# Ordering of the vector engine's tile drain against the head-norm reads of the `up` buffer in the attention stage

A Trainium2 kernel in raw Bass, reviewed for correctness before it was run.

## The reference

~~~python
import jax, jax.numpy as jnp
from jax import lax
import numpy as np
D_MODEL = 2048
BATCH = 1
SEQ = 256
DEPTH = 2
GRID_W = 64
N_MIXERS = 2
NORM_EPS = 1e-6
SSM_EXPAND = 2
D_INNER = SSM_EXPAND * D_MODEL
SSM_HEAD_DIM = 64
SSM_HEADS = D_INNER // SSM_HEAD_DIM
SSM_GROUPS = 8
SSM_STATE = 128
SSM_CONV_W = 5
SSM_CHUNK = 128
CONV_DIM = D_INNER + 2 * SSM_GROUPS * SSM_STATE
SSM_IN_DIM = D_INNER + CONV_DIM + 2 * SSM_HEADS
ATT_HEAD_DIM = 128
ATT_HEADS = D_MODEL // ATT_HEAD_DIM
ATT_KV_HEADS = 4
ATT_REP = ATT_HEADS // ATT_KV_HEADS
ATT_Q_BLOCK = 128
ROPE_THETA = 10000.0
ROPE_AXIS_DIM = ATT_HEAD_DIM // 2
QKV_DIM = (ATT_HEADS + 2 * ATT_KV_HEADS) * ATT_HEAD_DIM
D_FF = 5632
FFN_CONV_W = 3
N_SSM_LAYERS = (DEPTH + 1) // N_MIXERS
N_ATT_LAYERS = DEPTH // N_MIXERS
kernel_name = "hybrid_ssd_axial_gqa_convffn_encoder"
def rms_norm(x, w):
    xf = x.astype(jnp.float32)
    y = xf * lax.rsqrt(jnp.mean(xf * xf, axis=-1, keepdims=True) + NORM_EPS)
    return (y * w.astype(jnp.float32)).astype(x.dtype)
def depthwise_conv_centred(x, w, b):
    pad = w.shape[0] // 2
    y = lax.conv_general_dilated(
        x, w[:, None, :].astype(x.dtype), window_strides=(1,), padding=[(pad, pad)],
        dimension_numbers=("NWC", "WIO", "NWC"), feature_group_count=x.shape[-1])
    return y + b.astype(x.dtype)
def segsum(a):
    t = a.shape[-1]
    cs = jnp.cumsum(a, axis=-1)
    diff = cs[..., :, None] - cs[..., None, :]
    mask = jnp.tril(jnp.ones((t, t), dtype=bool))
    return jnp.where(mask, diff, -jnp.inf)
def ssd_scan(x, dt, A, B, C):
    b, l, h, p = x.shape
    g, n = B.shape[2], B.shape[3]
    r = h // g
    T = SSM_CHUNK
    c = l // T
    xdt = (x * dt[..., None]).reshape(b, c, T, g, r, p)
    a = (dt * A).reshape(b, c, T, g, r).transpose(0, 3, 4, 1, 2)
    Bc = B.reshape(b, c, T, g, n)
    Cc = C.reshape(b, c, T, g, n)
    a_cum = jnp.cumsum(a, axis=-1)
    decay_in = jnp.exp(segsum(a))
    cb = jnp.einsum('bclgn,bcsgn->bcgls', Cc, Bc)
    y_diag = jnp.einsum('bcgls,bgrcls,bcsgrp->bclgrp', cb, decay_in, xdt)
    decay_states = jnp.exp(a_cum[..., -1:] - a_cum)
    states = jnp.einsum('bcsgn,bgrcs,bcsgrp->bcgrpn', Bc, decay_states, xdt)
    states = jnp.concatenate([jnp.zeros_like(states[:, :1]), states], axis=1)
    chunk_a = jnp.pad(a_cum[..., -1], ((0, 0), (0, 0), (0, 0), (1, 0)))
    chunk_decay = jnp.exp(segsum(chunk_a))
    new_states = jnp.einsum('bgrzc,bcgrpn->bzgrpn', chunk_decay, states)
    prev_states = new_states[:, :-1]
    y_off = jnp.einsum('bclgn,bcgrpn,bgrcl->bclgrp', Cc, prev_states, jnp.exp(a_cum))
    return (y_diag + y_off).reshape(b, l, h, p)
def ssd_mixer(hn, w_in, conv_w, conv_b, dt_bias, a_log, d_skip, norm_w, w_out):
    b, l, _ = hn.shape
    f32 = jnp.float32
    zxbcdt = hn @ w_in
    z, xbc, dt_raw = jnp.split(zxbcdt, [D_INNER, D_INNER + CONV_DIM], axis=-1)
    xbc = jax.nn.silu(depthwise_conv_centred(xbc, conv_w, conv_b))
    xs, Bm, Cm = jnp.split(xbc, [D_INNER, D_INNER + SSM_GROUPS * SSM_STATE], axis=-1)
    xs = xs.reshape(b, l, SSM_HEADS, SSM_HEAD_DIM).astype(f32)
    Bm = Bm.reshape(b, l, SSM_GROUPS, SSM_STATE).astype(f32)
    Cm = Cm.reshape(b, l, SSM_GROUPS, SSM_STATE).astype(f32)
    dt = jax.nn.softplus(dt_raw.astype(f32).reshape(b, l, 2, SSM_HEADS) + dt_bias.astype(f32))
    A = -jnp.exp(a_log.astype(f32))
    y_fwd = ssd_scan(xs, dt[:, :, 0], A[0], Bm, Cm)
    flip = lambda t: jnp.flip(t, axis=1)
    y_bwd = flip(ssd_scan(flip(xs), flip(dt[:, :, 1]), A[1], flip(Bm), flip(Cm)))
    y = y_fwd + y_bwd + xs * d_skip.astype(f32)[:, None]
    y = y.reshape(b, l, D_INNER) * jax.nn.silu(z.astype(f32))
    yg = y.reshape(b, l, SSM_GROUPS, D_INNER // SSM_GROUPS)
    yg = yg * lax.rsqrt(jnp.mean(yg * yg, axis=-1, keepdims=True) + NORM_EPS)
    y = yg.reshape(b, l, D_INNER) * norm_w.astype(f32)
    return y.astype(hn.dtype) @ w_out
def axial_rope_tables(l):
    rows = l // GRID_W
    row_id = jnp.repeat(jnp.arange(rows), GRID_W)
    col_id = jnp.arange(rows * GRID_W) % GRID_W
    half = ROPE_AXIS_DIM // 2
    inv_freq = ROPE_THETA ** (-jnp.arange(half, dtype=jnp.float32) / half)
    pos = jnp.stack([row_id, col_id], axis=-1).astype(jnp.float32)
    ang = pos[:, :, None] * inv_freq
    return jnp.cos(ang), jnp.sin(ang)
def apply_axial_rope(x, cos, sin):
    b, l, h, d = x.shape
    xr = x.reshape(b, l, h, 2, 2, d // 4)
    x1, x2 = xr[..., 0, :], xr[..., 1, :]
    c = cos[None, :, None]
    s = sin[None, :, None]
    out = jnp.stack([x1 * c - x2 * s, x2 * c + x1 * s], axis=-2)
    return out.reshape(b, l, h, d)
def head_rms_norm(x, w):
    xf = x.astype(jnp.float32)
    return xf * lax.rsqrt(jnp.mean(xf * xf, axis=-1, keepdims=True) + NORM_EPS) * w.astype(jnp.float32)
def gqa_mixer(hn, w_qkv, q_norm_w, k_norm_w, w_o, cos, sin):
    b, l, _ = hn.shape
    qkv = hn @ w_qkv
    q, k, v = jnp.split(qkv, [ATT_HEADS * ATT_HEAD_DIM, (ATT_HEADS + ATT_KV_HEADS) * ATT_HEAD_DIM], axis=-1)
    q = apply_axial_rope(head_rms_norm(q.reshape(b, l, ATT_HEADS, ATT_HEAD_DIM), q_norm_w), cos, sin)
    k = apply_axial_rope(head_rms_norm(k.reshape(b, l, ATT_KV_HEADS, ATT_HEAD_DIM), k_norm_w), cos, sin)
    v = v.reshape(b, l, ATT_KV_HEADS, ATT_HEAD_DIM)
    q = q * (ATT_HEAD_DIM ** -0.5)
    nblk = l // ATT_Q_BLOCK
    qb = q.reshape(b, nblk, ATT_Q_BLOCK, ATT_KV_HEADS, ATT_REP, ATT_HEAD_DIM).transpose(1, 0, 2, 3, 4, 5)
    def attend(q_blk):
        s = jnp.einsum('bqkrd,bskd->bkrqs', q_blk, k)
        p = jax.nn.softmax(s, axis=-1)
        return jnp.einsum('bkrqs,bskd->bqkrd', p.astype(v.dtype), v)
    o = lax.map(attend, qb)
    o = o.transpose(1, 0, 2, 3, 4, 5).reshape(b, l, ATT_HEADS * ATT_HEAD_DIM)
    return o.astype(hn.dtype) @ w_o
def conv_ffn(hn, w_up, conv_w, conv_b, w_down):
    u = depthwise_conv_centred(hn @ w_up, conv_w, conv_b)
    gate, val = jnp.split(u, 2, axis=-1)
    return (jax.nn.silu(gate) * val) @ w_down
def setup_inputs(seed: int = 0) -> dict:
    key = jax.random.key(seed)
    ks = jax.random.split(key, 20)
    f32 = jnp.float32
    nrm = lambda k, shape, scale: jax.random.normal(k, shape, f32) * scale
    dt0 = jnp.exp(jax.random.uniform(ks[6], (N_SSM_LAYERS, 2, SSM_HEADS), f32,
                                     jnp.log(1e-3), jnp.log(1e-1)))
    return {
        "x": nrm(ks[0], (BATCH, SEQ, D_MODEL), 1.0),
        "norm_mix_w": 1.0 + nrm(ks[1], (DEPTH, D_MODEL), 0.02),
        "norm_ffn_w": 1.0 + nrm(ks[2], (DEPTH, D_MODEL), 0.02),
        "ssm_w_in": nrm(ks[3], (N_SSM_LAYERS, D_MODEL, SSM_IN_DIM), D_MODEL ** -0.5),
        "ssm_conv_w": nrm(ks[4], (N_SSM_LAYERS, SSM_CONV_W, CONV_DIM), SSM_CONV_W ** -0.5),
        "ssm_conv_b": nrm(ks[5], (N_SSM_LAYERS, CONV_DIM), 0.02),
        "ssm_dt_bias": dt0 + jnp.log(-jnp.expm1(-dt0)),
        "ssm_a_log": jnp.log(jax.random.uniform(ks[7], (N_SSM_LAYERS, 2, SSM_HEADS), f32, 1.0, 16.0)),
        "ssm_d": 1.0 + nrm(ks[8], (N_SSM_LAYERS, SSM_HEADS), 0.02),
        "ssm_norm_w": 1.0 + nrm(ks[9], (N_SSM_LAYERS, D_INNER), 0.02),
        "ssm_w_out": nrm(ks[10], (N_SSM_LAYERS, D_INNER, D_MODEL), D_INNER ** -0.5),
        "att_w_qkv": nrm(ks[11], (N_ATT_LAYERS, D_MODEL, QKV_DIM), D_MODEL ** -0.5),
        "att_q_norm_w": 1.0 + nrm(ks[12], (N_ATT_LAYERS, ATT_HEAD_DIM), 0.02),
        "att_k_norm_w": 1.0 + nrm(ks[13], (N_ATT_LAYERS, ATT_HEAD_DIM), 0.02),
        "att_w_o": nrm(ks[14], (N_ATT_LAYERS, ATT_HEADS * ATT_HEAD_DIM, D_MODEL), D_MODEL ** -0.5),
        "ffn_w_up": nrm(ks[15], (DEPTH, D_MODEL, 2 * D_FF), D_MODEL ** -0.5),
        "ffn_conv_w": nrm(ks[16], (DEPTH, FFN_CONV_W, 2 * D_FF), FFN_CONV_W ** -0.5),
        "ffn_conv_b": nrm(ks[17], (DEPTH, 2 * D_FF), 0.02),
        "ffn_w_down": nrm(ks[18], (DEPTH, D_FF, D_MODEL), D_FF ** -0.5),
    }
def reference(x, norm_mix_w, norm_ffn_w, ssm_w_in, ssm_conv_w, ssm_conv_b, ssm_dt_bias, ssm_a_log,
              ssm_d, ssm_norm_w, ssm_w_out, att_w_qkv, att_q_norm_w, att_k_norm_w, att_w_o,
              ffn_w_up, ffn_conv_w, ffn_conv_b, ffn_w_down):
    l = x.shape[1]
    cos, sin = axial_rope_tables(l)
    h = x
    for i in range(DEPTH):
        hn = rms_norm(h, norm_mix_w[i])
        j = i // N_MIXERS
        if i % N_MIXERS == 0:
            mix = ssd_mixer(hn, ssm_w_in[j], ssm_conv_w[j], ssm_conv_b[j], ssm_dt_bias[j],
                            ssm_a_log[j], ssm_d[j], ssm_norm_w[j], ssm_w_out[j])
        else:
            mix = gqa_mixer(hn, att_w_qkv[j], att_q_norm_w[j], att_k_norm_w[j], att_w_o[j], cos, sin)
        h = h + mix
        h = h + conv_ffn(rms_norm(h, norm_ffn_w[i]), ffn_w_up[i], ffn_conv_w[i], ffn_conv_b[i], ffn_w_down[i])
    return h
_drawn_inputs = setup_inputs
def setup_inputs(seed=0):
    import zlib
    import numpy as np
    out = dict(_drawn_inputs(seed))
    spreads = {}
    factors = {'norm_ffn_w': 3.49,
     'ssm_d': 7.147,
     'ssm_norm_w': 3.477,
     'att_q_norm_w': 29.026,
     'att_k_norm_w': 24.814,
     'ffn_conv_b': 3.591}
    for name, (base, spread) in spreads.items():
        noise = np.random.default_rng([zlib.crc32(name.encode()), seed]).standard_normal(out[name].shape)
        drawn = base * np.exp(spread * noise) if base else spread * noise
        out[name] = __import__('jax').numpy.asarray(drawn.astype(out[name].dtype))
    for name, factor in factors.items():
        out[name] = (out[name] * factor).astype(out[name].dtype)
    return out
~~~

## The kernel before

This version failed with a data race:

~~~text
RaceCondition: Single-core race (core 0)
WRITE(up) without proper synchronization with prior op READ(up) which is DVE instruction #1960, but this WRITE is only synchronized with DVE instructions through #1959.
Prior Instruction I-5311 : DVE TensorScalarPtr wait:S[dve_step]>=437 out=[dt.float32@qn_set:[[512, 128], [1, 256]]] in=[dt.float32@up_set+262:[[520, 128], [1, 256]], dt.float32@par_set+1123:[[1124, 128], [1, 1]], dt.float32@rinv_set:[[256, 128], [1, 256]]] op0=AluOpType.mult reverse0=False op1=AluOpType.mult reverse1=False apply_transpose=False is_tensor_scalar_addr=False is_scalar_tensor_tensor=True is_tensor_tensor_scan=False negate_second_output=False  update:S[qn_ready]++1
Current Instruction I-5317 : DVE TensorTensor wait:S[low_ready]>=204 out=[dt.float32@up_set+262:[[520, 128], [1, 256]]] in=[dt.float32@bank1_set:[[512, 128], [1, 256]], dt.float32@low_set+256:[[512, 128], [1, 256]]] op=AluOpType.add  update:S[sum_ready]++1
~~~

Parts that the change does not touch are left out, as marked.

~~~python
from contextlib import ExitStack
import numpy as np
import concourse.bass as bass
from concourse import mybir
F32 = mybir.dt.float32
F32R = mybir.dt.float32r
ALU = mybir.AluOpType
ACT = mybir.ActivationFunctionType
AX_X = mybir.AxisListType.X
SSM_STEPS, ATT_STEPS, ATT_STEPS0 = 25, 18, 9
P = 128
T = 256
D = 2048
KD = D // P
EPS = 1e-6
GROUPS = 8
HPG = 8
D_INNER = 4096
KI = D_INNER // P
XPG = KI // GROUPS
SSM_TAPS = 5
GT = 2 + 2 * XPG
CONV_TILES = 2 + XPG
KV = 4
REP = 4
HD = 128
AT = 2 + REP
GRID_W = 64
ATT_ORDER = [0, 2, 3, 4, 5]
FF = 5632
PAIRS = FF // P
FFN_TAPS = 3
CHUNK = 8
RING = 4
LEAD = 3
# ... lines 36 to 38 left out
STAGES = [
    ("dt", 1, 1, KD), ("ssm", GT, GROUPS, KD), ("ssm_out", 2, KD // 2, KI),
    ("up0", 2, PAIRS, KD), ("down0", 2, KD // 2, PAIRS),
    ("att", AT, KV, KD), ("att_out", 2, KD // 2, KD),
    ("up1", 2, PAIRS, KD), ("down1", 2, KD // 2, PAIRS),
]
# ... lines 45 to 52 left out
STAGE, SIZES = plan()
PARAM_PARTS = [("norm_mix", 2 * KD), ("norm_ffn", 2 * KD), ("ssm_norm", KI), ("ssm_d", KI),
# ... lines 55 to 57 left out
PARAM = {}
PARAM_COLS = 0
# ... lines 60 to 62 left out
CW = CONV_TILES * (SSM_TAPS + 1)
FW = 2 * (FFN_TAPS + 1)
IDENT, CAUSAL, ONES, ANTI, ROT, COS, SIN = 0, 128, 256, 512, 768, 896, 1152
CONST_COLS = 1408
# ... lines 67 to 75 left out
def turns(eng, n, body, head=0, tail=0):
    for t in range(head):
        body(At(t, t))
    if n - tail - head > 1:
        with eng.Fori(head, n - tail) as i:
            body(At(head, i))
    else:
        for t in range(head, n - tail):
            body(At(t, t))
# ... lines 85 to 89 left out
class Steps:
    def __init__(self, eng, sem):
        self.eng, self.sem, self.base, self.n = eng, sem, 0, 0
    def enter(self, turn, per, first=None):
        if turn.first == 0:
            self.start = self.base + self.n
            self.off = 0 if first is None else first - per
        off = self.off if turn.first > 0 else 0
        self.base = turn.value * per + (self.start + off)
        self.n = 0
        self.want = per if turn.first > 0 or first is None else first
    def leave(self):
        assert self.n == self.want, f"a turn has {self.n} steps, not {self.want}"
# ... lines 103 to 107 left out
    def sync(self):
        if not isinstance(self.base, int) or self.base + self.n > 0:
            self.eng.wait_ge(self.sem, self.base + self.n)
def trunk(nc, a, out):
    with ExitStack() as ctx:
        def sem(name):
            return ctx.enter_context(nc.semaphore(name))
        def sb(scope, name, shape, dt=F32):
            return scope.enter_context(nc.sbuf_tensor(name, shape, dt))
# ... lines 117 to 167 left out
        bank = [ctx.enter_context(nc.psum_tensor(f"bank{n}", [P, 512], F32)) for n in range(8)]
# ... lines 169 to 210 left out
        yn_ready, yn_hi, yn_split = sem("yn_ready"), sem("yn_hi"), sem("yn_split")
        qsq_ready, qssq_ready, qrms_ready, qn_ready = sem("qsq_ready"), sem("qssq_ready"), sem("qrms_ready"), sem("qn_ready")
        rot_ready, cos_ready, rope_ready = sem("rot_ready"), sem("cos_ready"), sem("rope_ready")
        scores_ready, max_ready, exps_ready, p_ready = sem("scores_ready"), sem("max_ready"), sem("exps_ready"), sem("p_ready")
# ... lines 215 to 225 left out
        NORMS = ["norm_mix", "norm_ffn", "norm_mix", "norm_ffn"]
# ... lines 227 to 247 left out
        def _(pool):
# ... lines 249 to 264 left out
            def ssm_section(turn, u, prev, new=True):
                if new and u in (2, 4, 6, 8):
                    for k in (u - 2, u - 1):
                        hd = at(0, HPG, turn, k)
# ... lines 269 to 275 left out
                        pool.tensor_tensor(diagonal, diagonal, p.rearrange("p (n c) -> p n c", c=P),
                                           ALU.add).then_inc(mix_ready, 1)
                for j in {7: (1,), 9: (2,)}.get(u, ()) if new else ():
                    add_gated(turn, j)
                if u == 1 and prev:
                    add_gated(turn + -1, 3)
            def add_gated(g, j):
                e = at(0, XPG - 1, g, j - 1)
                done(pool, gsq_ready, at(0, XPG, g, j))
                if j > 1:
                    done(pool, gsq_added, e + -1)
                pool.tensor_tensor(gacc[:], sq[:, 0, :] if j == 1 else gacc[:], sq[:, j % 2, :],
                                   ALU.add).then_inc(gsq_added, 1)
            def att_section(turn, u, prev):
                w = u - 1 if u > 0 else AT - 1
                if w == 1 or (u == 0 and not prev):
                    return
                t = turn if u > 0 else turn + -1
                e = at(0, AT - 1, t, ATT_ORDER.index(w))
                done(pool, qn_ready, e)
                done(pool, rope_ready, e + -1)
                pool.tensor_tensor(qc[:], qn[:, w % 2, :], const_cols(COS, T), ALU.mult).then_inc(cos_ready, 1)
# ... lines 298 to 308 left out
            add_squares(2)
            turns(pool, KV, lambda t: [att_section(t, u, t.first > 0) for u in range(AT)], head=1)
            att_section(At(KV, KV), 0, True)
            add_squares(3)
        @block.scalar
        def _(act):
# ... lines 315 to 340 left out
            def stage(name, body, tail=1):
                st = STAGE[name]
                turns(act, st["steps"], lambda t: body(t, at(st["chunk"], st["chunks"], t), at(st["tile"], st["per"], t), st),
                      head=1 if name in ("ssm", "att") else 0, tail=tail)
            def residual(n, last=False):
                def body(turn, c, t, st):
                    m = len(st["cut"])
                    for k in range(2):
# ... lines 349 to 352 left out
                        if not last:
                            square(n, turn, k)
                        else:
                            e = at(3 * KD, 2, turn, k)
                            done(act, h_ready, e)
# ... lines 358 to 391 left out
            def ssm_evac(c, t, turn, u):
# ... lines 393 to 396 left out
                if u < CONV_TILES:
                    done(act, conv_ready, at(0, CONV_TILES, turn, u))
                    to = bc[:, u, :] if u < 2 else xc[:, u - 2, :]
                    act.activation(to, cv[:, (t + u).slot(2), :], ACT.Silu).then_inc(silu_ready, 1)
                else:
                    done(act, sum_ready, t + u)
                    act.activation(zs[:, u - CONV_TILES, :], up[:, (t + u).slot(2), pad:pad + T], ACT.Silu).then_inc(silu_ready, 1)
            def ssm_side(turn, u, prev, new=True):
                if new and u in (2, 4, 6, 8):
                    for k in (u - 2, u - 1):
                        done(act, exponent_ready, at(0, HPG, turn, k))
                        m, p = mix[:, k % 2, :], part[:, k % 2, :]
                        act.activation(m, m, ACT.Exp)
                        act.activation(p, p, ACT.Exp).then_inc(exp_ready, 1)
                if new and 3 <= u < 3 + XPG:
                    j = u - 3
                    done(act, xt_turned, at(0, XPG, turn, j))
                    act.copy(xt[:, j, :, :].rearrange("p a b -> p (a b)"), bank[3][:, 0:T]).then_inc(xt_ready, 1)
                for j in {6: (0,), 7: (1,), 9: (2,)}.get(u, ()) if new else ():
                    gated_square(turn, j)
                if prev:
# ... lines 418 to 428 left out
            def gated_square(g, j):
                e = at(0, XPG, g, j)
                done(act, gated_ready, e)
                done(act, gsq_added, at(0, XPG - 1, g, j - 2 if j >= 2 else -1))
                act.activation(sq[:, j % 2, :], zs[:, j, :], ACT.Square).then_inc(gsq_ready, 1)
            def ssm(turn, c, t, st):
# ... lines 435 to 437 left out
            def att_side(turn, u, prev, new=True):
                for lag, part_of in ((5, "o"), (4, "pt"), (3, "exp"), (1, "rms")):
                    w, g = (u - lag, turn) if u >= lag else (u - lag + AT, turn + -1)
                    if w == 1 or (g is turn and not new) or (g is not turn and not prev):
                        continue
                    q = at(0, REP, g, w - 2)
                    e = at(0, AT - 1, g, ATT_ORDER.index(w))
                    if part_of == "o" and w >= 2:
                        done(act, o_sum, q)
                        act.copy(o[:, ds(q.value), 0:T], bank[6][:, 0:T]).then_inc(o_hi, 1)
                    if part_of == "pt" and w >= 2:
                        done(act, pt_turned, q)
                        done(act, o_sum, q + -2)
                        act.copy(pt[:, w % 2, :], bank[5][:]).then_inc(pt_ready, 1)
                    if part_of == "exp" and w >= 2:
                        done(act, max_ready, q)
                        for i in range(2):
# ... lines 455 to 457 left out
                    if part_of == "rms":
                        done(act, qssq_ready, e)
                        act.activation(rms[:], bank[2][:, 0:T], ACT.Sqrt, bias=eps[:], scale=1.0 / HD).then_inc(qrms_ready, 1)
                if new and u == 5:
                    done(act, vt_turned, turn)
                    act.copy(vt.rearrange("p a b -> p (a b)"), bank[7][:, 0:T]).then_inc(vt_ready, 1)
            def att(turn, c, t, st):
                for u in range(AT):
                    split(c + (2 * u + LEAD))
                    split(c + (2 * u + 1 + LEAD))
# ... lines 468 to 501 left out
        def _(dve):
# ... lines 503 to 517 left out
            def convolve(t, w, taps):
# ... lines 519 to 522 left out
                for k in others:
# ... lines 524 to 526 left out
                    if k == others[-1]:
                        last.then_inc(conv_ready, 1)
                    else:
                        step.mark(last)
            def norm(n):
# ... lines 532 to 548 left out
            def stage(name, body, per_turn, first=None, tail=1):
                st = STAGE[name]
                def turn_of(t):
                    step.enter(t, per_turn, first)
                    body(t, at(st["chunk"], st["chunks"], t), at(st["tile"], st["per"], t), st)
                    step.leave()
                turns(dve, st["steps"], turn_of, head=1 if name in ("ssm", "att") else 0, tail=tail)
                step.end(st["steps"], per_turn)
            def residual(n):
# ... lines 558 to 572 left out
                    step.mark(dve.tensor_copy(fw[:], par[:, ds(turn.value * FW + (PARAM["ffn_conv"] + layer * PAIRS * FW), FW)]))
                    for k in range(2):
                        split(c + (2 * k + LEAD))
                        split(c + (2 * k + 1 + LEAD))
                        drain(t + k, middle(t + k))
                        if k == 0:
                            done(dve, gate_ready, pair + -1)
                        step.sync()
                        convolve(t + k, fw[:, k * (FFN_TAPS + 1):(k + 1) * (FFN_TAPS + 1)], FFN_TAPS)
                    done(dve, gate_ready, pair)
                    done(dve, ff_hi, pair + -1)
                    done(dve, ff_ready, pair + -1)
                    done(dve, conv_ready, at(GROUPS * CONV_TILES + layer * 2 * PAIRS, 2, turn, 1))
                    dve.tensor_tensor(prod[:], cv[:, (t + 1).slot(2), :], gate[:], ALU.mult).then_inc(prod_ready, 1)
                    done(dve, ff_hi, pair)
                    dve.tensor_tensor(ff[:, ds(turn.value), T:2 * T], prod[:], ff[:, ds(turn.value), 0:T].bitcast(F32),
                                      ALU.subtract).then_inc(ff_ready, 1)
                return body
            def dt_tables(c, t):
                split(c + LEAD)
                split(c + (1 + LEAD))
                w = mix.rearrange("p a (b c) -> p (a b) c", c=T)
                x, w1, w2, w3 = (w[:, k, :] for k in range(4))
                w4, one = part[:, 0, :], part[:, 1, :]
                half = P // 2
                def next_step(ins):
                    step.mark(ins)
                    step.sync()
                drain(t, x)
                next_step(dve.tensor_scalar(x, x, column("dt_bias", 0), None, ALU.add))
                dve.scalar_tensor_tensor(w1, x, -1.0, x, ALU.mult, ALU.min).then_inc(dt_u, 1)
                dve.wait_ge(dt_exp, 1)
                dve.tensor_scalar(w3, w2, 1.0, None, ALU.add).then_inc(dt_u, 1)
                dve.wait_ge(dt_log, 1)
                dve.wait_ge(dt_u, 2)
                next_step(dve.tensor_scalar(w3, w3, -1.0, None, ALU.add))
                next_step(dve.tensor_scalar(w4, w3, 0.0, None, ALU.is_equal))
                next_step(dve.tensor_tensor(w3, w3, w4, ALU.add))
                next_step(dve.tensor_tensor(w1, w1, w4, ALU.add))
                next_step(dve.reciprocal(w3, w3))
                next_step(dve.tensor_tensor(w1, w1, w3, ALU.mult))
                next_step(dve.tensor_tensor(w1, w1, w2, ALU.mult))
                next_step(dve.scalar_tensor_tensor(w4, x, 0.0, w1, ALU.max, ALU.add))
                dve.tensor_scalar(w1, w4, 2.0 ** -63, None, ALU.max).then_inc(dt_dt, 1)
                dve.wait_ge(dt_decay, 1)
                next_step(dve.tensor_scalar(dec[:, 1:2], dec[:, 0:1], -1.0, None, ALU.mult))
                next_step(dve.tensor_scalar(x, w4, dec[:, 1:2], None, ALU.mult))
                next_step(dve.memset(one, 1.0))
                next_step(dve.tensor_tensor_scan(w3, one, x, 0.0, ALU.mult, ALU.add))
                dve.tensor_tensor(w3[half:P, :], x[half:P, :], w3[half:P, :], ALU.subtract).then_inc(dt_rows, 1)
                dve.wait_ge(dt_rows, 1)
                dve.wait_ge(rows_hi, 1)
                dve.wait_ge(dt_lnd, 1)
                dve.tensor_tensor(one, w2, w3, ALU.subtract)
                dve.tensor_tensor(rows[:, T:2 * T], w3, rows[:, 0:T].bitcast(F32), ALU.subtract).then_inc(rows_ready, 1)
            def group_tables(turn):
                done(dve, exponent_ready, at(0, HPG, turn, -1))
                g = turn.value * HPG
                dve.tensor_copy(tabg[:], tab[:, :, :, ds(g, HPG)])
                dve.tensor_copy(sel[:], ident.rearrange("p (a b) -> p a b", a=2)[:, :, ds(g, HPG)])
                dve.tensor_copy(cw[:], par[:, ds(turn.value * CW + PARAM["ssm_conv"], CW)]).then_inc(group_ready, 1)
                done(dve, group_ready, turn)
            def ssm_section(turn, u, prev, new=True):
                last = turn + -1
                if new and u in (2, 4, 6, 8):
                    if u == 2:
                        done(dve, cb_ready, turn)
                        done(dve, mix_ready, at(0, HPG, turn, -1))
                        b = bank[2]
                        dve.tensor_tensor(cbm[:], b[:], const_cols(CAUSAL, 2 * T), ALU.mult)
                        dve.tensor_tensor(cbp.rearrange("p (n c) -> p n c", c=P), b.rearrange("p (n c) -> p n c", c=P)[:, 0::3, :],
                                          const_cols(ANTI, T).rearrange("p (n c) -> p n c", c=P), ALU.mult).then_inc(cbm_ready, 1)
                    done(dve, y_ready, at(0, XPG, turn, (u - 2) // 2 - 1))
                    for k in (u - 2, u - 1):
                        done(dve, decay_ready, at(0, HPG, turn, k))
                        m, p, b = mix[:, k % 2, :], part[:, k % 2, :], bank[4 + k % 2]
                        fwd, bwd = b[:, 0:T], b[:, T:2 * T]
                        for x, r, blk, way in ((m[:, 0:T], fwd, 0, 0), (p[:, P:T], fwd[:, P:T], 1, 0),
                                               (m[:, T:2 * T], bwd, 1, 1), (p[:, 0:P], bwd[:, 0:P], 0, 1)):
                            ins = dve.tensor_scalar(x, r, tabg[:, 2 + blk, way, k:k + 1], tabg[:, blk, way, k:k + 1],
                                                    ALU.add, ALU.min)
                        ins.then_inc(exponent_ready, 1)
                for j, g in {5: ((0, turn),), 7: ((1, turn),), 9: ((2, turn),), 1: ((3, last),)}.get(u, ()):
                    if g is turn and not new or g is last and not prev:
                        continue
                    e = at(0, XPG, g, j)
                    done(dve, y_ready, e)
                    for q in range(2):
                        rows_of = slice(q * P // 2, (q + 1) * P // 2)
                        ins = dve.scalar_tensor_tensor(xc[rows_of, j, :], xc[rows_of, j, :], par[rows_of, ds(e.value + PARAM["ssm_d"])],
                                                       bank[6][rows_of, q * T:(q + 1) * T], ALU.mult, ALU.add)
                    ins.then_inc(y_taken, 1)
                for j, g in {6: ((0, turn),), 7: ((1, turn),), 9: ((2, turn),), 1: ((3, last),)}.get(u, ()):
                    if g is turn and not new or g is last and not prev:
                        continue
                    e = at(0, XPG, g, j)
                    done(dve, y_taken, e)
                    done(dve, silu_ready, at(0, GT, g, CONV_TILES + j))
                    dve.tensor_tensor(zs[:, j, :], xc[:, j, :], zs[:, j, :], ALU.mult).then_inc(gated_ready, 1)
                if prev and u == 3:
                    done(dve, grms_ready, last)
                    step.mark(dve.reciprocal(rinv[:], rms[:]))
                    step.sync()
                if prev and u in (3, 5):
                    for j in (u - 3, u - 2):
                        e = at(0, XPG, last, j)
                        done(dve, gated_ready, e)
                        done(dve, yn_hi, e + -2)
                        done(dve, yn_split, e + -2)
                        dve.scalar_tensor_tensor(normed[:, j % 2, :], zs[:, j, :], column("ssm_norm", e.value), rinv[:],
                                                 ALU.mult, ALU.mult).then_inc(yn_ready, 1)
                    for j in (u - 3, u - 2):
                        e = at(0, XPG, last, j)
                        done(dve, yn_hi, e)
                        dve.tensor_tensor(y[:, ds(e.value), T:2 * T], normed[:, j % 2, :], y[:, ds(e.value), 0:T].bitcast(F32),
                                          ALU.subtract).then_inc(yn_split, 1)
            def ssm(turn, c, t, st):
                for u in range(GT):
                    if u == 0:
                        group_tables(turn)
                    split(c + (2 * u + LEAD))
                    split(c + (2 * u + 1 + LEAD))
                    done(dve, silu_ready, at(0, GT, turn, u - 2))
                    drain(t + u, middle(t + u))
                    if u < CONV_TILES:
                        convolve(t + u, cw[:, u * (SSM_TAPS + 1):(u + 1) * (SSM_TAPS + 1)], SSM_TAPS)
                    ssm_section(turn, u, turn.first > 0)
            def att_section(turn, u, prev, new=True):
                def lagged(lag):
                    w, g = (u - lag, turn) if u >= lag else (u - lag + AT, turn + -1)
                    if w == 1 or (g is turn and not new) or (g is not turn and not prev):
                        return None
                    return w, at(0, REP, g, w - 2), at(0, AT - 1, g, ATT_ORDER.index(w))
                if (x := lagged(3)) and x[0] >= 2:
                    w, q, e = x
                    done(dve, scores_ready, q)
                    done(dve, exps_ready, q + -1)
                    step.mark(dve.tensor_reduce(mx[:, 0:2], bank[4].rearrange("p (a b) -> p a b", a=2), AX_X, ALU.max))
                    step.sync()
                    dve.tensor_scalar(mx[:, 2:4], mx[:, 0:2], -HD ** -0.5, None, ALU.mult).then_inc(max_ready, 1)
                if (x := lagged(5)) and x[0] >= 2:
                    w, q, e = x
                    done(dve, o_hi, q)
                    dve.tensor_tensor(o[:, ds(q.value), T:2 * T], bank[6][:, 0:T], o[:, ds(q.value), 0:T].bitcast(F32),
                                      ALU.subtract).then_inc(o_ready, 1)
                if x := lagged(2):
                    w, q, e = x
                    done(dve, rot_ready, e)
                    step.mark(dve.tensor_tensor(qs[:], bank[3][:, 0:T], const_cols(SIN, T), ALU.mult))
                    step.sync()
                    done(dve, cos_ready, e)
                    if w == 0:
                        done(dve, scores_ready, q + 1)
                    dve.tensor_tensor(kr[:] if w == 0 else qr[:, w % 2, :], qc[:], qs[:], ALU.add).then_inc(rope_ready, 1)
                if x := lagged(1):
                    w, q, e = x
                    done(dve, qrms_ready, e)
                    step.mark(dve.reciprocal(rinv[:], rms[:]))
                    step.sync()
                    done(dve, rope_ready, e + -2)
                    t = at(STAGE["att"]["tile"], AT, turn if u >= 1 else turn + -1, w)
                    dve.scalar_tensor_tensor(qn[:, w % 2, :], middle(t), column("k_norm" if w == 0 else "q_norm", 0), rinv[:],
                                             ALU.mult, ALU.mult).then_inc(qn_ready, 1)
                if (x := lagged(3)) and x[0] >= 2:
                    w, q, e = x
                    done(dve, exps_ready, q)
                    step.mark(dve.reciprocal(mx[:, 6:8], mx[:, 4:6]))
                    step.sync()
                    for i in range(2):
                        ins = dve.tensor_scalar(pr[:, w % 2, i, :], pr[:, w % 2, i, :], mx[:, 6 + i:7 + i], None, ALU.mult)
                    ins.then_inc(p_ready, 1)
            def att(turn, c, t, st):
                for u in range(AT):
                    split(c + (2 * u + LEAD))
                    split(c + (2 * u + 1 + LEAD))
                    drain(t + u, vs[:] if u == 1 else middle(t + u))
                    att_section(turn, u, turn.first > 0)
            for c in range(LEAD):
                split(At(c, c))
            norm(0)
            dt_tables(At(0, 0), At(0, 0))
            dve.wait_ge(tab_ready, 1)
            stage("ssm", ssm, SSM_STEPS, SSM_STEPS - 1)
            for u in (1, 3, 5):
                ssm_section(At(GROUPS, GROUPS), u, True, new=False)
            stage("ssm_out", residual(1), 0)
            norm(1)
            stage("up0", ffn_up(0), 5)
            stage("down0", residual(2), 0)
            norm(2)
            stage("att", att, ATT_STEPS, ATT_STEPS0)
            for u in range(5):
                att_section(At(KV, KV), u, True, new=False)
            stage("att_out", residual(3), 0)
            norm(3)
            stage("up1", ffn_up(1), 5)
            stage("down1", residual(4), 0)
        @block.tensor
        def _(pe):
            pe.wait_ge(consts_in, 32)
            def project(c, t, cut, x, ready=None, chunks=None):
                done(pe, sum_ready, t + -2)
                to = bank[t.slot(2)]
                k = 0
                total = sum(cut)
                for n, size in enumerate(cut):
                    done(pe, lo_ready, c + n)
                    slot = (c + n).slot(RING)
                    for i in range(size):
                        if ready:
                            ready(k)
                        hi, lo = w_hi[:, slot, i * P:(i + 1) * P], w_lo[:, slot, i * P:(i + 1) * P]
                        wide = (to[:], hi, x[:, k, :])
                        slim = (to[:, 0:T], lo, x[:, k, 0:T])
                        if k < total - 1:
                            pe.matmul(*wide, start=k == 0, stop=False)
                            ins = pe.matmul(*slim, start=False, stop=False)
                        else:
                            pe.matmul(*slim, start=False, stop=False)
                            ins = pe.matmul(*wide, start=False, stop=True)
                        k += 1
                    ins.then_inc(chunk_used, 1)
                    if chunks and n in chunks:
                        chunks[n]()
            def norm_sum(n):
                pe.wait_ge(sq_added, (n + 1) * KD)
                pe.matmul(b_norm[:, 0:T], ones, acc[:], start=True, stop=True).then_inc(ssq_ready, 1)
            def stage(name, x, ready=None):
                st = STAGE[name]
                def body(turn):
                    c, t = at(st["chunk"], st["chunks"], turn), at(st["tile"], st["per"], turn)
                    for u in range(st["per"]):
                        first = u == 0 and turn.first == 0 and isinstance(turn.value, int)
                        project(c + u * len(st["cut"]), t + u, st["cut"], x, ready if first else None)
                turns(pe, st["steps"], body, head=1)
            def hn_tile(n):
                return lambda k: pe.wait_ge(hn_ready, n * KD + k + 1)
            def ff_tile(layer):
                return lambda k: pe.wait_ge(ff_ready, layer * PAIRS + k + 1)
            def turn_tables():
                pe.wait_ge(rows_ready, 1)
                for k, src in enumerate((mix[:, 1, 0:T], part[:, 1, :])):
                    for s in range(2):
                        ins = pe.transpose(bank[3][:, (2 * k + s) * P:(2 * k + s + 1) * P], src[:, s * P:(s + 1) * P], ident)
                ins.then_inc(tab_turned, 1)
            def y_of_pair(g, j):
                e = at(0, XPG, g, j)
                done(pe, xt_ready, e)
                done(pe, y_taken, e + -1)
                for q in range(2):
                    done(pe, mix_ready, at(0, HPG, g, 2 * j + q))
                    for s in range(2):
                        ins = pe.matmul(bank[6][:, q * T:(q + 1) * T], xt[:, j, s, :], mix[:, q, s * T:(s + 1) * T],
                                        start=s == 0, stop=s == 1)
                ins.then_inc(y_ready, 1)
            def group_sum(g):
                done(pe, gsq_added, at(0, XPG - 1, g, XPG - 2))
                pe.matmul(b_norm[:, 0:T], ones, gacc[:], start=True, stop=True).then_inc(gssq_ready, 1)
            def ssm_side(turn, u):
                if u in (1, 3, 5, 7):
                    if u == 1:
                        done(pe, group_ready, turn)
                    for k in (u - 1, u):
                        done(pe, exponent_ready, at(0, HPG, turn, k - 2))
                        for way in range(2):
                            to = bank[4 + k % 2][:, way * T:(way + 1) * T]
                            unit = sel[:, way, k:k + 1].broadcast_to([P, P])
                            pe.matmul(to, unit, rows[:, 0:T], start=True, stop=False)
                            ins = pe.matmul(to, unit, rows[:, T:2 * T], start=False, stop=True)
                        ins.then_inc(decay_ready, 1)
                if u == 2:
                    done(pe, silu_ready, at(0, GT, turn, 1))
                    for s in range(2):
                        ins = pe.matmul(bank[2][:, s * T:(s + 1) * T], bc[:, 0, s * P:(s + 1) * P], bc[:, 1, :], start=True, stop=True)
                    ins.then_inc(cb_ready, 1)
                if 3 <= u < 3 + XPG:
                    j = u - 3
                    done(pe, silu_ready, at(0, GT, turn, 2 + j))
                    done(pe, xt_ready, at(0, XPG, turn, j - 1))
                    for s in range(2):
                        ins = pe.transpose(bank[3][:, s * P:(s + 1) * P], xc[:, j, s * P:(s + 1) * P], ident)
                    ins.then_inc(xt_turned, 1)
                if u in (4, 6, 8):
                    y_of_pair(turn, (u - 4) // 2)
            def ssm(turn):
                st = STAGE["ssm"]
                c, t = at(st["chunk"], st["chunks"], turn), at(st["tile"], st["per"], turn)
                prev = turn.first > 0
                for u in range(GT):
                    project(c + 2 * u, t + u, st["cut"], hn)
                    if prev and u == 0:
                        y_of_pair(turn + -1, 3)
                    if prev and u == 2:
                        group_sum(turn + -1)
                    ssm_side(turn, u)
            def att_side(turn, u, prev, new=True):
                def lagged(lag):
                    w, g = (u - lag, turn) if u >= lag else (u - lag + AT, turn + -1)
                    if w == 1 or (g is turn and not new) or (g is not turn and not prev):
                        return None
                    return w, at(0, REP, g, w - 2), at(0, AT - 1, g, ATT_ORDER.index(w))
                if (x := lagged(5)) and x[0] >= 2:
                    w, q, e = x
                    done(pe, pt_ready, q)
                    done(pe, vt_ready, turn + -1 if u < 5 else turn)
                    done(pe, o_ready, q + -1)
                    for s in range(2):
                        ins = pe.matmul(bank[6][:, 0:T], vt[:, s, :], pt[:, w % 2, s * T:(s + 1) * T], start=s == 0, stop=s == 1)
                    ins.then_inc(o_sum, 1)
                if (x := lagged(4)) and x[0] >= 2:
                    w, q, e = x
                    done(pe, p_ready, q)
                    done(pe, pt_ready, q + -1)
                    for s in range(2):
                        for i in range(2):
                            ins = pe.transpose(bank[5][:, s * T + i * P:s * T + (i + 1) * P], pr[:, w % 2, i, s * P:(s + 1) * P], ident)
                    ins.then_inc(pt_turned, 1)
                if (x := lagged(3)) and x[0] >= 2:
                    w, q, e = x
                    done(pe, rope_ready, e)
                    done(pe, exps_ready, q + -1)
                    for i in range(2):
                        ins = pe.matmul(bank[4][:, i * T:(i + 1) * T], qr[:, w % 2, i * P:(i + 1) * P], kr[:], start=True, stop=True)
                    ins.then_inc(scores_ready, 1)
                if x := lagged(2):
                    w, q, e = x
                    done(pe, qn_ready, e)
                    done(pe, rope_ready, e + -1)
                    pe.matmul(bank[3][:, 0:T], const_cols(ROT, P), qn[:, w % 2, :], start=True, stop=True).then_inc(rot_ready, 1)
                if x := lagged(1):
                    w, q, e = x
                    done(pe, qsq_ready, e)
                    done(pe, qrms_ready, e + -1)
                    pe.matmul(bank[2][:, 0:T], ones, sq[:, w % 2, :], start=True, stop=True).then_inc(qssq_ready, 1)
                if new and u == 5:
                    done(pe, sum_ready, at(STAGE["att"]["tile"], AT, turn, 1))
                    for s in range(2):
                        ins = pe.transpose(bank[7][:, s * P:(s + 1) * P], vs[:, s * P:(s + 1) * P], ident)
                    ins.then_inc(vt_turned, 1)
            def att(turn):
                st = STAGE["att"]
                c, t = at(st["chunk"], st["chunks"], turn), at(st["tile"], st["per"], turn)
                first = turn.first == 0
                for u in range(AT):
                    project(c + 2 * u, t + u, st["cut"], hn, hn_tile(2) if first and u == 0 else None)
                    att_side(turn, u, not first)
            norm_sum(0)
            project(At(0, 0), At(0, 0), STAGE["dt"]["cut"], hn, hn_tile(0))
            turn_tables()
            turns(pe, GROUPS, ssm, head=1)
            y_of_pair(At(GROUPS - 1, GROUPS - 1), 3)
# ... lines 924 to 939 left out
def constants():
# ... lines 941 to 946 left out
    for m in range(HD):
        if (m // quarter) % 2 == 0:
            rot[m + quarter, m] = -1.0
        else:
            rot[m - quarter, m] = 1.0
    inv = (f(10000.0) ** (-np.arange(quarter, dtype=f) / f(quarter))).astype(f)
# ... lines 953 to 965 left out
def kernel(**inputs):
# ... lines 967 to 998 left out
    a = {name[3:]: nc.dram_tensor(name, x.shape, F32, kind="ExternalInput").ap() for name, x in arrays.items()}
    out = nc.dram_tensor("out", (P, KD, T), F32, kind="ExternalOutput").ap()
# ... lines 1001 to 1005 left out
~~~

## The change

In the attention stage, each projected tile is drained from PSUM into one of two halves of `up` and read one section later to build the normalised q or k tile `qn`. The change makes the vector engine wait, before each drain, on the `qn_ready` count of the tile two places back, which last used that half. The v tile is skipped because it is drained to `vs`. The first two sections of a turn refer to the previous turn, and only when there is one.

~~~diff
--- before.py
+++ after.py
@@ -744,8 +744,11 @@
             def att(turn, c, t, st):
                 for u in range(AT):
                     split(c + (2 * u + LEAD))
                     split(c + (2 * u + 1 + LEAD))
+                    w = (u - 2) % AT
+                    if w != 1 and (u >= 2 or turn.first > 0):
+                        done(dve, qn_ready, at(0, AT - 1, turn if u >= 2 else turn + -1, ATT_ORDER.index(w)))
                     drain(t + u, vs[:] if u == 1 else middle(t + u))
                     att_section(turn, u, turn.first > 0)
             for c in range(LEAD):
                 split(At(c, c))
~~~

## The check

The check is the build for the chip, then a run in the instruction-level simulator with its race detector on. The run must end, and the outputs must be finite and agree with the reference within bounds. The ways it can end:

A. it passes
B. a data race: two accesses to the same memory (SBUF, PSUM or DRAM) that nothing orders, a PSUM bank conflict among them
C. a semaphore race: a wait that different increments can meet, or an increment or clear that is not ordered with a wait and can change what the wait sees
D. deadlock or hang: instructions wait on each other for ever, whether the build finds the cycle, the simulator stops, or the run times out
E. NaN or inf turns up in an output or on the way
F. wrong values: finite, but they differ from the reference by more than the check allows
G. a read of memory that was never written or still holds another tile's data, or an access out of bounds
H. the build refuses the kernel: no space, an operand or instruction that the hardware rules do not allow, or a check of the builder such as low-precision accumulation
I. the chip stops the program with an error

## The review, before the run

**The reported race.** The att stage starts at tile 1+80+16+88+16 = 201. The failing wait `low_ready>=204` is therefore tile 203, u=2, slot 1. It overwrote tile 201 (w=0), which the `qn` op had read. The new wait at u=2 has w=0 and index 0, so `qn_ready` >= 1, which is that op's own increment.

**All trips of the new wait.** Section u-1 issues `qn` for w=u-2, so each awaited increment precedes the wait in DVE order.
- u=0 waits for w=4 of the previous turn, issued at u=5.
- u=1 waits for w=5 of the previous turn, issued at u=0.
- u=2, 4, 5 wait for w=0, 2, 3.
- u=3 skips w=1. Its slot was last read by the previous turn's w=5, already awaited at u=1. In turn 0 that slot held tile 200, and norm(2) lies between.
- In turn 0, u=0 and u=1 are skipped by `turn.first > 0`. In the loop, `turn + -1` is the idiom used elsewhere.

There are five `qn_ready` increments per turn, matching `AT - 1`. Only DVE increments the semaphore. No wait refers to later work, so no cycle is added. `group_ready` already uses a same-engine wait this way.

**Step counts.** No marks are added. A full turn has 4+5+5+4 = 18 and the first has 1+3+4+1 = 9, as declared.

**Act's use of `up`.** The square that feeds `qsq_ready` is not shown. DVE's `qn` follows `qrms_ready`, which follows `qssq_ready` and `qsq_ready`, so that read is ordered too.

**Later hazards, never reached before:**
- `rinv`: the reciprocal for e waits on `qrms_ready` e. PE's sum for e comes after its rot matmul waited on `qn_ready` e-1. For w=2, that wait happened at u=2.
- `rms`: the same chain orders Act's rewrite after DVE's read.
- `qn` slots: w=0 and w=2 share slot 0, and `rope_ready, e + -2` alone would not cover w=2. DVE waited on `rot_ready` and `cos_ready` of w=0 in section u=2, so it is safe.
- `qs`: `rot_ready` e implies `rope_ready` e-1.
- `qr`, `kr`: the scores waits in section part lag 3 cover slot reuse. `kr` also waits on `scores_ready, q + 1`.
- `mx[:,0:4]`: `exps_ready` q-1 implies `max_ready` q-1. `mx[:,4:6]`: `max_ready` q+1 follows a `step.sync()` that covers the earlier reciprocal.
- `mx[:,6:8]`, `pr`: `exps_ready` q+1 follows `pt_turned` q on Act, hence `p_ready` q.
- `vs`: the next drain follows `low_ready` of a projection that PE issues after the vt transposes.
- `vt`: Act rewrites it after `vt_turned`, behind the previous group's output matmuls on in-order PE.
- After the loop, `rot_ready` of the last tile at u=1 of the tail covers the last `qn` reads before att_out drains.

**PSUM banks.** Bank 4 goes PE, DVE max, Act exp, then PE after `exps_ready`. Bank 6 goes PE, Act, DVE, then PE after `o_ready`. Banks 2, 3, 5 and 7 each have one reader, and PE waits for it. The PSUM page of the Trainium skill makes shared-bank access an error even between reads; here those reads are serialised.

**Progress.** PE at u needs DVE results from section u-1. DVE at u needs PE and Act results from u. Act issues exp before rms, while DVE supplies max first. No cycle was found.

**Numerics.** Large norm factors give scaled scores with a spread of several hundred, so softmax is sharp. The max is subtracted before exp, projections use hi/lo splits, and scores use full F32 tiles. Rotation signs and transposes match the reference.

**Least trust.** The unshown Act square and evacuation in `att`, and the hidden `residual` body that runs after it, deserve the least trust. Their waits could not be read, and the previous run stopped before most of this stage executed.

Chances: A 75%, B 10%, C 2%, D 3%, E 1%, F 6%, G 1%, H 1%, I 1%.

Forecast: A

## The result

The version passed the check.

## Why

**The reported pair.** Counting stages, the attention tiles start at 1 + 80 + 16 + 88 + 16 = 201. The failing drain waited for `low_ready>=204` and wrote offset 262, so by that count it is tile 203, section u=2 of the first turn. The read it raced with wrote `qn` slot 0 from the same half of `up`, which fits tile 201, w=0.

In the old order, section u=1 ended with the `qn` operation for w=0. Section u=2 then drained before `att_section` waited on `rot_ready`. That wait would have covered the read, but it came after the write. PE's projection of tile 203 waits for `done(pe, sum_ready, t + -2)`, which is the drain of tile 201 and not its later reader. The report agrees: the write was synchronised only through #1959, one short of #1960.

**The new wait.** `done(dve, qn_ready, at(0, AT - 1, ...))` stands before `drain`. Section u-1 issues `qn` for w = u-2, so the awaited increment always comes earlier in the same queue.
- u=2, 4 and 5 name w=0, 2 and 3 of the same turn.
- u=0 and u=1 name w=4 and w=5 of the previous turn.
- u=3 needs nothing for w=1, because that tile went to `vs`. From the second turn on, the half it writes was last read for the previous turn's w=5, which u=1 already awaited.

By the old order, u=4 and u=5 were exposed in the same way as u=2 of the first turn: no DVE wait shown stands between the `qn` operation and the next drain. At u=0, u=1 and u=2 of later turns the preceding section follows `qn` with the reciprocal into `mx[:, 6:8]` and its `step.sync()`, which synchronises DVE through a later instruction than `qn`. The earlier run stopped at its first report, so u=4 and u=5 were not run there.

**Small slips (not run).**
- With lag 1 in place of lag 2, in the `u >= 2` tests as well, DVE at u=1 would wait before `drain` for the `qn` of w=0. That operation stands later in the same queue, in `att_section` of u=1, so DVE would wait on itself.
- With w in place of `ATT_ORDER.index(w)`, u=4 would ask for a third increment when only w=0 and w=2 had been issued. DVE would again block its own later `qn`.
- Marking the `qn` operation as a step in place of its `qn_ready` increment would give 13 steps in the first turn, and `leave()` asserts 9.

**Step counts.** The change adds a wait and no mark. A full turn has 4 + 5 + 5 + 4 = 18 steps and the first has 1 + 3 + 4 + 1 = 9, matching `ATT_STEPS, ATT_STEPS0`.

**Neighbouring buffers.** `qn` is the closest case. w=0 and w=2 are consecutive in `ATT_ORDER` and share slot 0, so `done(dve, rope_ready, e + -2)` does not cover w=0 when w=2 is written. DVE had already waited for `rot_ready` and `cos_ready` of w=0 in section u=2, so both readers had finished. For `kr`, `done(dve, scores_ready, q + 1)` holds the rewrite until the previous turn's last scores exist, and PE issues those scores before the rotation of w=0.

**Numbers.** `q_norm` and `k_norm` are scaled up strongly, so the softmax is sharp. The negated maximum is formed in `mx[:, 2:4]` ahead of the exponentials. The passing comparison shows that the accuracy is enough for this data.

**What is not settled.** The pass does not show which of the new waits are strictly needed. The bodies of `drain`, `split`, `norm` and Act's square are left out, so their share in the ordering could not be read in full.

## On a chip

The VectorE page of the Trainium skill reports stale same-engine reads after writes when no semaphore stands between them, but it gives no measurement of a write after a read. The pass therefore does not say whether the old order would have gone wrong on silicon. Agreement within the bounds on a chip remains to be tested.

## The review in hindsight

The forecast was right. The deciding step was "Section u-1 issues `qn` for w=u-2, so each awaited increment precedes the wait in DVE order." It settles both that the wait covers the right DVE read and that it does not wait for later work of its own queue. The section-by-section list, with the skipped v tile and the two sections that reach back a turn, then went through every trip.

Two places were thinner. For turn 0 at u=3 the review says "norm(2) lies between", and the body of `norm` is left out; that line asserts an order without naming a wait. The review also did not say that u=4 and u=5 had the same exposure before the change. That would have shown why a wait at the reported place alone was not enough.

## What to carry to other kernels

When a race report names two instructions of one engine, find the wait that would cover the earlier one and check whether it stands after the later one in program order. A fix that waits on the engine's own semaphore must name an increment issued earlier in that queue, so write out the lag, the index order and the skipped items for every section of a turn. A detector run stops at its first report, so look for the same pattern in the other sections before running again.
